# A change to a kernel

A Trainium2 kernel in raw Bass for eight cores. Each change is traced through the code before it is run; then its result is given, and at the end why.

## The inputs

From the reference program:

~~~python
D_MODEL = 1024
BATCH = 8
SEQ = 2048
DEPTH = 1
PLE_DIM = 256
D_FF = 2816
CONV_CH = 512
CONV_K = 3
SSM_WIDTH = 512
SSM_GROUP = 16
SSM_GROUPS = SSM_WIDTH // SSM_GROUP
SSM_STATE = 64
ALPHA = (2.0 * DEPTH) ** 0.25
BETA = (8.0 * DEPTH) ** -0.25
LN_EPS = 1e-5
IN_COLS = 3 * CONV_CH + SSM_WIDTH + 2 * D_MODEL
def setup_inputs(seed: int = 0) -> dict:
    key = jax.random.key(seed)
    ks = jax.random.split(key, 40)
    f32 = jnp.float32
    nrm = lambda k, shape, s: (jax.random.normal(k, shape, f32) * s)
    L = DEPTH
    def gain(k):
        return 1.0 + nrm(k, (L, D_MODEL), 0.01)
    def bias(k, n=D_MODEL):
        return nrm(k, (L, n), 0.01)
    n_idx = jnp.arange(SSM_STATE, dtype=f32)
    lam_re = -0.5 + nrm(ks[20], (L, SSM_GROUPS, SSM_STATE), 0.01)
    lam_im = math.pi * n_idx[None, None, :] + nrm(ks[21], (L, SSM_GROUPS, SSM_STATE), 0.01)
    log_step = jax.random.uniform(ks[22], (L, SSM_GROUPS), f32,
                                  math.log(0.001), math.log(0.1))
    return {
        "x": jax.random.normal(ks[0], (BATCH, SEQ, D_MODEL), f32),
        "p": jax.random.normal(ks[1], (DEPTH, BATCH, SEQ, PLE_DIM), f32),
        "ffn1_w_in": nrm(ks[2], (L, D_MODEL, 2 * D_FF), D_MODEL ** -0.5),
        "ffn1_w_out": nrm(ks[3], (L, D_FF, D_MODEL), BETA * D_FF ** -0.5),
        "ln1_g": gain(ks[4]),
        "ln1_b": bias(ks[5]),
        "mix_w_in": nrm(ks[6], (L, D_MODEL, IN_COLS), D_MODEL ** -0.5),
        "conv_w": nrm(ks[7], (L, CONV_K, CONV_CH), CONV_K ** -0.5),
        "conv_b": bias(ks[8], CONV_CH),
        "conv_w_out": nrm(ks[9], (L, CONV_CH, D_MODEL), BETA * CONV_CH ** -0.5),
        "ssm_lam_re": lam_re,
        "ssm_lam_im": lam_im,
        "ssm_log_step": log_step,
        "ssm_b_re": nrm(ks[23], (L, SSM_GROUPS, SSM_STATE, SSM_GROUP), (2.0 * SSM_GROUP) ** -0.5),
        "ssm_b_im": nrm(ks[24], (L, SSM_GROUPS, SSM_STATE, SSM_GROUP), (2.0 * SSM_GROUP) ** -0.5),
        "ssm_c_re": nrm(ks[25], (L, SSM_GROUPS, SSM_GROUP, SSM_STATE), (2.0 * SSM_STATE) ** -0.5),
        "ssm_c_im": nrm(ks[26], (L, SSM_GROUPS, SSM_GROUP, SSM_STATE), (2.0 * SSM_STATE) ** -0.5),
        "ssm_d": nrm(ks[27], (L, SSM_GROUPS, SSM_GROUP), 1.0),
        "ssm_w_glu": nrm(ks[28], (L, SSM_WIDTH, 2 * D_MODEL), BETA * SSM_WIDTH ** -0.5),
        "mix_w_out": nrm(ks[29], (L, D_MODEL, D_MODEL), BETA * D_MODEL ** -0.5),
        "ln2_g": gain(ks[10]),
        "ln2_b": bias(ks[11]),
        "ffn2_w_in": nrm(ks[12], (L, D_MODEL, 2 * D_FF), D_MODEL ** -0.5),
        "ffn2_w_out": nrm(ks[13], (L, D_FF, D_MODEL), BETA * D_FF ** -0.5),
        "ln3_g": gain(ks[14]),
        "ln3_b": bias(ks[15]),
        "ple_w_in": nrm(ks[16], (L, PLE_DIM, D_MODEL), BETA * PLE_DIM ** -0.5),
        "ple_w_gate": nrm(ks[17], (L, D_MODEL, D_MODEL), D_MODEL ** -0.5),
        "ln4_g": gain(ks[18]),
        "ln4_b": bias(ks[19]),
    }
~~~

## The kernel

This version passes the check below. Parts that the changes do not touch are left out, as marked.

~~~python
import math
from contextlib import ExitStack
import numpy as np
import concourse.bass as bass
import concourse.mybir as mybir
from concourse.bass_utils import run_bass_kernel_spmd
F32 = mybir.dt.float32
BF16 = mybir.dt.bfloat16
U8 = mybir.dt.uint8
AF = mybir.ActivationFunctionType
ALU = mybir.AluOpType
D = 1024
SEQ = 2048
DFF = 2816
NF = DFF // 128
NJ = NF // 2
PLE = 256
# ... lines 18 to 27 stand in the diff
KB = 1024
def chunk_of(k):
    return [i for i, (a, b) in enumerate(WCH) if a <= k < b][0]
def mixer_order():
    def cc(ct):
        return [("cc", ct, th) for th in range(2)]
    def cb(ct):
        return [("cb", ct, th) for th in range(2)]
    def gx(ft):
        return [("gx", ft, th) for th in range(2)]
    def gc(ft):
        return [("gc", ft, th) for th in range(2)]
    def su(a, b):
        return [("su", s) for s in range(a, b)]
    def half(th):
        return [("cc", 0, th), ("cc", 1, th)]
    out = half(0) + su(0, 4) + half(1) + su(4, 7) + cb(0) + su(7, 8) + [("ut", q) for q in range(4)]
    out += [("e", 0)] + cc(2) + cb(1) + gx(0) + [("e", 1)] + cc(3) + cb(2) + gx(1) + [("e", 2)] + cb(3) + [("e", 3)]
    out += gx(2) + gx(3) + gc(0) + gc(1) + gc(4) + gc(5) + gc(6) + gc(7) + [("y", 0), ("y", 1)] + gc(2)
    out += [("y", 2), ("y", 3)]
    out += gc(3) + [("st", kt) for kt in range(4)]
    for ft, th in MERGE:
# ... lines 50 to 67 stand in the diff
            if s > 0:
# ... lines 69 to 81 stand in the diff
        embed_at = {3: (0,), 4: (1,), 5: (2, 3), 6: (4,), 7: (5, 6)}
        for s in range(8):
            out.append(("o", m, 1, s))
            if s > 0:
# ... lines 86 to 92 stand in the diff
def banks_of_uses():
    out, last, seen, b = {}, {}, [0] * 8, 0
    for k in psum_order():
        n = 1 if k[0] in ONE_BANK or k[0] == "gc" and k[2] < PRE else 2
        if b + n > 8:
            b = 0
        out[k] = (b, seen[b], [p for p in {last[i]: 0 for i in range(b, b + n) if i in last}])
        seen[b] += 1
        last.update((i, k) for i in range(b, b + n))
        b = (b + n) % 8
    return out
BANKS = banks_of_uses()
def weight_order():
    out = []
    for m in range(2):
# ... lines 108 to 112 left out
        out += [(("cc", m, 0), c), (("su", m), a), (("cb", m), b), (("cc", m, 1), c)]
# ... lines 114 to 116 left out
        out += [(("pg", m, 0), c), (("pg", m, 1), b)]
# ... lines 118 to 122 left out
def last_use_of_weights(key):
# ... lines 124 to 127 left out
    if key[0] == "su":
        return ("su", key[1], 7)
# ... lines 130 to 135 left out
    return ("pg", key[1], 7)
LN_SEQ = [{"o": (k[1], 2 * k[-2]), "mo": (k[1], 1), "pe": (k[1], 3)}[k[0]] + (k[-1],)
          for k in psum_order() if k[0] in ("o", "mo", "pe")]
LN_N = {k: i for i, k in enumerate(LN_SEQ)}
def tile_no(m, ln, s):
    return LN_N[m, ln, s]
def build_program():
# ... lines 143 to 145 left out
        return nc.dram_tensor(name, list(shape), F32, kind="ExternalInput").ap()
# ... lines 147 to 150 left out
    wo_d = [din("ffn%d_w_out" % i, (128, NF, D)) for i in (1, 2)]
    lng_d = [din("ln%d_g" % i, (1, D)) for i in range(1, 5)]
    lnb_d = [din("ln%d_b" % i, (1, D)) for i in range(1, 5)]
# ... lines 154 to 167 left out
    OFF = {}
# ... lines 169 to 185 left out
    def misc(shape, dtype=F32):
        nonlocal mo
        n = 1
        for s in shape:
            n *= s
        v = view(mo, dtype, shape)
        mo = (mo + n * (4 if dtype == F32 else 2) + 63) // 64 * 64
        return v
# ... lines 194 to 197 left out
    H = view(R1o, BF16, [NF, 1024])
    WOUT = view(R2o, BF16, [NF, 1024])
    WS = [view(OFF["R3"] + 8 * KB * i, BF16, [4096]) for i in range(3)] + [view(R2o + 36 * KB, BF16, [4096])]
    WS8 = [w.rearrange("p (k c) -> p k c", k=8) for w in WS]
    TOEP = view(OFF["S5C"], BF16, [32, 128])
    PT = view(OFF["S5C"] + 8 * KB, BF16, [32, 2, 64])
    QB = view(OFF["S5C"] + 16 * KB, BF16, [16, 2, 128])
    CSP = view(OFF["S5C"], F32, [2, 16, 129])
    IDF = misc([128])
    IDB = misc([128], BF16)
    XBo = mo
    MASK4 = misc([512])
    PWR = misc([2, 16, 8])
    mo = max(mo, XBo + 4 * KB)
    XB = [view(XBo + 2 * KB * i, BF16, [1024]) for i in range(2)]
    CW = misc([4, 4])
    VH = misc([2, 4, 2])
    SC = misc([16, 2])
    RHO = misc([16])
    P128 = misc([2, 16])
    CT = misc([2, 16, 2])
    DSK = misc([32])
    LNS = [misc([6]) for _ in range(2)]
    HALFPI = misc([1])
    ZZ1o = mo
    SM = misc([22, 16])
    PW = misc([2, 16, 9])
    mo = ZZ1o + 4160
    TO = mo
    TMPA = [misc([512]) for _ in range(2)]
    EPS4 = misc([1])
    EPS1 = misc([1])
    EPS16 = misc([1])
    MHALF = misc([1])
    assert mo <= OFF["MISC"] + 16000
    GBs = view(OFF["GB"], F32, [6, 16, 16])
    PN = view(OFF["X"], F32, [16, 2, 128])
    QN = view(OFF["X"] + 16 * KB, F32, [16, 2, 128])
    PNB = view(OFF["X"] + 16 * KB, BF16, [16, 2, 128])
    TMASK = view(OFF["X"] + 24 * KB, F32, [2, 4, 128])
    TA = view(R2o, F32, [16, 128])
    (LR, LI, LS, DT, AA, TH, MAG, ZR, ZI, T1, T2, T3, T4,
     AR, DEN, WR, WI, ER, NI, IR, II) = [SM[:, i, :] for i in range(21)]
    CS = view(R1o, F32, [2, 16, 128])
    SU4 = view(R1o + 16 * KB, BF16, [32, 8, 16])
    UT = view(R1o + 24 * KB, BF16, [32, 128])
    V = view(R1o + 32 * KB, F32, [16, 2, 128])
    TR = [view(R1o + 48 * KB + 4 * KB * i, F32, [4, 2, 128]) for i in range(2)]
    SBF = view(R1o + 56 * KB, BF16, [16, 2, 128])
    CBZ = view(R1o + 64 * KB, BF16, [4, 1024])
# ... lines 248 to 256 left out
    HF = view(R1o, F32, [NF, 512])
    WPI, PTT = [H[:, 6:22, 128 * i:128 * i + 128].rearrange("p (k a) c -> p k a c", k=2) for i in range(2)]
    GB4 = [HF[:, 6:22, 64 * i:64 * i + 64] for i in (2, 3)]
    EEp = [view(ZZ1o, F32, [16, 64]), HF[:, 6:22, 256:320]]
# ... lines 261 to 263 left out
    PSALL = es.enter_context(nc.psum_tensor("psall", [128, 4096], F32))
    def bank(key, h=0):
        b = BANKS[key][0] + h
        return PSALL[:, 512 * b:512 * b + 512]
    def pair(key):
        b = BANKS[key][0]
        return PSALL[:, 512 * b:512 * b + 1024]
# ... lines 271 to 303 left out
    s_tm = sem("mixer_tmp")
    s_sbf = sem("sbf_done")
    s_silu = sem("silu_done")
    s_sig = sem("sigmoid_done")
    s_conv = sem("conv_done")
    s_z0 = sem("conv_first_term")
    def full(eng, key):
        eng.wait_ge(s_full, PSN[key] + 1)
    def free(ins, key):
        ins.then_inc(s_free[BANKS[key][0]], 1)
    def wait_freed(eng, key):
        eng.wait_ge(s_free[BANKS[key][0]], BANKS[key][1] + 1)
    x_v = x_d.rearrange("(m c s) d -> m c s d", m=2, s=8)
# ... lines 317 to 323 stand in the diff
        sp.wait_ge(s_pw, 1)
        sp.dma_start(out=cs_d, in_=CSP[:, :, :, 0:128]).then_inc(s_cs[0], 16)
        for m in range(2):
            for ln in range(3):
                if ln == 1:
                    if m == 0:
                        sp.wait_ge(s_cs[0], 16)
                    full(sp, ("o", m, 0, 7))
                    sp.dma_start(out=CS, in_=cs_d).then_inc(s_cs[1], 16)
                if ln == 1:
                    sp.wait_ge(s_tm, 16 * m + 4)
                elif ln == 2:
                    sp.wait_ge(s_y, tile_no(m, 1, 7) + 1)
                elif m == 1:
                    sp.wait_ge(s_y, tile_no(0, 2, 7) + 1)
                else:
                    sp.wait_ge(s_ptdv, 2)
                sp.dma_start(out=GB[:, 0, :], in_=lng_d[ln][0].partition_broadcast(128)).then_inc(s_gb, 16)
                sp.dma_start(out=GB[:, 1, :], in_=lnb_d[ln][0].partition_broadcast(128)).then_inc(s_gb, 16)
                if ln == 0:
                    if m == 0:
                        wait_freed(sp, ("tp", 3))
                    else:
                        full(sp, ("f", 1, 0, 8, 0))
                    for s in range(8):
                        if m == 1:
                            sp.wait_ge(s_out[s], 16)
                        sp.dma_start(out=X[:, s, :], in_=x_v[m, :, s, :]).then_inc(s_x[s], 16)
            for i, src in enumerate((lng_d[3], lnb_d[3])):
                full(sp, ("o", m, 1, 2 + i))
                sp.dma_start(out=GB4[i], in_=src[0].partition_broadcast(128).rearrange("p (a b) -> p a b", a=16)
                             ).then_inc(s_gb4, 16)
            for s in range(8):
                a = 0
                if m == 1 and s == 7:
                    a = 512
                    sp.wait_ge(s_last, 1)
                    sp.dma_start(out=o_v[m, :, s, 0:a], in_=X[:, s, 0:a]).then_inc(s_out[s], 16)
                sp.wait_ge(s_y, tile_no(m, 3, s) + 1)
                sp.dma_start(out=o_v[m, :, s, a:1024], in_=X[:, s, a:1024]).then_inc(s_out[s], 16)
        for s in range(8):
            sp.wait_ge(s_out[s], 32 if s < 7 else 48)
    def pool_program(pool):
        def load_f(m, st, j, halves=(0, 1)):
# ... lines 368 to 374 left out
        def load(key, src):
# ... lines 376 to 379 left out
            pool.dma_start(out=WS[i][:, 0:n], in_=src).then_inc(s_ws[i], 16)
# ... lines 381 to 383 left out
        def load_xt(m, th, a=0, b=512):
            pool.dma_start(out=XT[:, :, th * 512 + a:th * 512 + b],
                           in_=xt_d[m, th].rearrange("p (k c) -> p k c", k=8)[:, :, a:b]).then_inc(s_xt[th], 16)
        def rstd(m, ln, s):
            n = tile_no(m, ln, s)
# ... lines 389 to 392 left out
        for h, s_half in enumerate((s_xt[0], s_xt_k)):
# ... lines 394 to 405 left out
        for m in range(2):
            for st in range(2):
# ... lines 408 to 422 left out
                if st == 0:
                    load(("cc", m, 0), mcc_d[0])
                    load(("su", m), msu_d)
# ... lines 426 to 433 left out
                    pool.wait_ge(s_sbf, 4 * m + 4)
# ... lines 435 to 441 left out
            for hf in range(2):
                load(("pg", m, hf), pwg_d[hf])
            if m == 0:
                load_f(1, 0, 0)
            for _, ln, s in [k for k in LN_SEQ if k[0] == m and k[1] >= 2]:
                if ln == 2 and s == 0:
                    full(pool, ("o", m, 1, 0))
                    pool.dma_start(out=WPI, in_=pwi_d.rearrange("p (k a c) -> p k a c", k=2, a=8)).then_inc(s_wpi, 16)
                if ln == 2 and s == 1:
                    full(pool, ("o", m, 1, 1))
                    pool.dma_start(out=PTT, in_=pt_d[m].rearrange("p (k a c) -> p k a c", k=2, a=8)).then_inc(s_p, 16)
                if m == 0 and ln == 2 and s == 7:
                    full(pool, ("o", 0, 1, 7))
                    load_f(1, 0, 1)
                if m == 0 and ln == 3 and s == 3:
                    full(pool, ("pg", 0, 3))
                    load_xt(1, 0)
                if m == 0 and ln == 3 and s == 6:
                    full(pool, ("pg", 0, 6))
                    load_xt(1, 1, 0, 384)
                if m == 0 and ln == 3 and s == 7:
                    full(pool, ("pg", 0, 7))
# ... lines 464 to 466 left out
                rstd(m, ln, s)
    def pe_program(pe):
# ... lines 469 to 477 left out
        def transposes(m, ln, s):
            key = ("t", m, ln, s)
            pe.wait_ge(s_xb, 24 * m + 8 * (ln - 1) + s + 1)
            take(key)
            psb = bank(key).bitcast(BF16)
# ... lines 483 to 485 left out
        def ffn_unit(m, st, f, th):
# ... lines 487 to 497 left out
            for h in range(2):
                for k in range(8):
                    if (m, st, f, th, h, k) == (0, 0, 0, 0, 0, 4):
                        pe.wait_ge(s_xt_k, 16)
                    ins = pe.matmul(bank(key, h), lhsT=w[:, k, 128 * h:128 * h + 128], rhs=XT[:, k, th * 512:(th + 1) * 512],
                                    start=k == 0, stop=k == 7)
            ins.then_inc(s_full, 1)
        def ffn_out(m, st, s):
            key = ("o", m, st, s)
            take(key)
            for h in range(2):
                for k in range(NF):
# ... lines 510 to 513 left out
                    ins = pe.matmul(bank(key, h), lhsT=H[:, k, s * 128:(s + 1) * 128],
                                    rhs=WOUT[:, k, h * 512:(h + 1) * 512], start=k == 0, stop=k == NF - 1)
            ins.then_inc(s_full, 1)
        def tables_pt(q):
# ... lines 518 to 522 left out
            for i in range(8):
                gp, ri = 4 * q + i // 2, i % 2
                ins = pe.transpose(pair(("pt", q))[:, i * 128:(i + 1) * 128], PN[:, gp, ri, :], IDF)
            ins.then_inc(s_full, 1)
        def tables_tp(q):
# ... lines 528 to 530 left out
            for par in range(2):
                sl = slice(par * 64, (par + 1) * 64)
                for gpl in range(4):
                    gp = 4 * q + gpl
                    for ri in range(2):
                        ins = pe.matmul(bank(("tp", q), par)[:, gpl * 128:(gpl + 1) * 128], lhsT=PNB[sl, gp, ri, :],
                                        rhs=QB[sl, gp, ri, :], start=ri == 0, stop=ri == 1)
            ins.then_inc(s_full, 1)
        def mixer_use(m, key):
            kind, full_key = key[0], (key[0], m) + key[1:]
            b0 = bank(full_key, 0)
            b1 = bank(full_key, 1) if kind not in ONE_BANK and not (kind == "gc" and key[1] < PRE) else b0
            if kind == "su":
                s = key[1]
                w = WS8[weights(("su", m))]
# ... lines 546 to 550 left out
            elif kind == "cc":
# ... lines 552 to 557 left out
                for h in range(2):
                    c0 = 256 * h + (ct % 2) * 128
                    for k in range(8):
                        ins = pe.matmul(bank(full_key, h), lhsT=w[:, k, c0:c0 + 128],
# ... lines 562 to 569 left out
            elif kind == "ut":
                q = key[1]
                if q == 0:
                    for s in range(4, 8):
                        wait_freed(pe, ("su", m, s))
# ... lines 575 to 579 left out
            elif kind == "e":
# ... lines 581 to 583 left out
                for gpl in range(4):
                    for par in range(2):
                        g = 2 * (4 * q + gpl) + par
                        for ri in range(2):
                            c0 = gpl * 256 + ri * 128
                            ins = pe.matmul(pair(full_key)[par * 64:(par + 1) * 64, c0:c0 + 128],
                                            lhsT=PT[:, g, ri, :], rhs=UT[:, g, :], start=True, stop=True)
# ... lines 591 to 598 left out
            elif kind == "gc":
                ft, th = key[1:]
                hs = slice(th * 512, (th + 1) * 512)
                w = WS[weights(("gc", m, ft // 2))][:, 1536 * (ft % 2):1536 * (ft % 2) + 1536]
                wgc = w[:, 0:1024].rearrange("p (k c) -> p k c", k=8)
                wco = w[:, 1024:1536].rearrange("p (k c) -> p k c", k=4)
                if ft == 0 and th == 0:
                    for i in range(4):
                        wait_freed(pe, ("cb", m, 2 + i // 2, i % 2))
                take(full_key)
                if ft >= PRE:
                    for k in range(8):
                        pe.matmul(b0, lhsT=wgc[:, k, :], rhs=XT[:, k, hs], start=k == 0, stop=k == 7)
                for k in range(4):
                    ins = pe.matmul(b1, lhsT=wco[:, k, :], rhs=CBZ[:, k, hs], start=k == 0, stop=k == 3)
            elif kind == "y":
# ... lines 615 to 629 stand in the diff
                wait_freed(pe, ("y", m, kt))
                take(full_key)
                psb = b0.bitcast(BF16)
                for t in range(8):
                    ins = pe.transpose(psb[:, t * 128:(t + 1) * 128], STM[:, t, kt * 128:(kt + 1) * 128], IDB)
            elif kind == "gs":
                ft, th = key[1:]
                hs = slice(th * 512, (th + 1) * 512)
                w = WS[weights(("gs", m, ft // 2))][:, 2048 * (ft % 2):2048 * (ft % 2) + 2048]
                wgs = w[:, 0:1024].rearrange("p (k c) -> p k c", k=8)
                wgb = w[:, 1536:2048].rearrange("p (k c) -> p k c", k=4)
                take(full_key)
                for k in range(8):
                    pe.matmul(b0, lhsT=wgs[:, k, :], rhs=XT[:, k, hs], start=k == 0, stop=k == 7)
                if (ft, th) == MERGE[0]:
# ... lines 645 to 648 left out
            else:
                ft, th = key[1:]
                hs = slice(th * 512, (th + 1) * 512)
# ... lines 652 to 657 left out
        def mix_out(m, s):
# ... lines 659 to 664 left out
            for h in range(2):
                for k in range(8):
                    ins = pe.matmul(bank(key, h), lhsT=MG[:, k, s * 128:(s + 1) * 128],
                                    rhs=WMO[:, k, h * 512:(h + 1) * 512], start=k == 0, stop=k == 7)
            ins.then_inc(s_full, 1)
        def gate(m, s):
            key = ("pg", m, s)
            sl = [weights(("pg", m, 0)), weights(("pg", m, 1))]
            wait_freed(pe, ("t", m, 3, s))
            take(key)
            for hf in range(2):
                for k in range(8):
                    ins = pe.matmul(bank(key, hf), lhsT=XT[:, k, s * 128:(s + 1) * 128],
                                    rhs=WS8[sl[hf]][:, k, :], start=k == 0, stop=k == 7)
            ins.then_inc(s_full, 1)
        def embed(m, s):
            key = ("pe", m, s)
            if s == 0:
                pe.wait_ge(s_p, 16 * (m + 1))
                pe.wait_ge(s_wpi, 16 * (m + 1))
            take(key)
            for hf in range(2):
                for kt in range(2):
                    ins = pe.matmul(bank(key, hf).rearrange("p (a c) -> p a c", a=4), lhsT=PTT[:, kt, s, :],
                                    rhs=WPI[:, kt, 4 * hf:4 * hf + 4, :], start=kt == 0, stop=kt == 1)
            ins.then_inc(s_full, 1)
        for key in psum_order():
# ... lines 692 to 704 left out
            elif kind == "pg":
                gate(*key[1:])
            elif kind == "pe":
                embed(*key[1:])
            else:
                mixer_use(key[1], (kind,) + key[2:])
    def act_program(act):
        def evac_t(m, ln, s):
            key = ("t", m, ln, s)
            full(act, key)
            free(act.activation(out=XT[:, :, s * 128:(s + 1) * 128],
                                in_=bank(key).bitcast(BF16).rearrange("p (a b) -> p a b", a=8), func=AF.Copy), key)
        def square(m, l, s, src_key):
            n = tile_no(m, l, s)
            if src_key is None:
                act.wait_ge(s_z4, 8 * m + s + 1)
            else:
                wait_freed(act, src_key)
            if s >= 2 and l in (0, 2):
                full(act, ("t", m, l + 1, s - 2))
            x, unused = X[:, s, :], JUNK if l == 1 else XB[s % 2]
            if l == 3:
                x, unused = x.rearrange("p (a b) -> p a b", a=16), EEp[s % 2]
            act.activation(out=unused, in_=x, func=AF.Square, accum_out=LNS[n % 2][:, 4:5]).then_inc(s_sq, 1)
        def cast(m, l, s):
            n = tile_no(m, l, s)
            act.wait_ge(s_y, n + 1)
            act.activation(out=XB[s % 2], in_=X[:, s, :], func=AF.Copy).then_inc(s_xb, 1)
        def tables_pt(q):
# ... lines 734 to 737 left out
            for i in range(4):
                gp = 4 * q + i
                ins = act.activation(out=PT[:, 2 * gp:2 * gp + 2, :, :],
                                     in_=pair(key)[:, i * 256:(i + 1) * 256].rearrange(
                                         "p (ri par n) -> p par ri n", ri=2, par=2), func=AF.Copy)
            free(ins, key)
        def tables_cast(i):
            if i < 2:
                act.wait_ge(s_ptdv, 2)
                act.activation(out=QB[:, 8 * i:8 * i + 8], in_=QN[:, 8 * i:8 * i + 8], func=AF.Copy).then_inc(s_ptan, 1)
            else:
                act.wait_ge(s_ptan, 4)
                for h in range(2):
# ... lines 751 to 757 stand in the diff
            if m == 0 and st == 0 and u == 2:
                act.wait_ge(s_v, 2)
                act.activation(out=MAG, in_=AA, func=AF.Exp)
                act.activation(out=RHO, in_=AA, func=AF.Exp, scale=8.0)
                act.activation(out=ER, in_=AA, func=AF.Exp, scale=-8.0)
                act.activation(out=ZI, in_=TH, func=AF.Sin, scale=1.0 / 32)
                act.activation(out=ZR, in_=TH, func=AF.Sin, scale=1.0 / 32, bias=HALFPI).then_inc(s_ptan, 1)
# ... lines 765 to 771 stand in the diff
        def mixer_use(m, key):
            kind, full_key = key[0], (key[0], m) + key[1:]
            b0 = bank(full_key, 0)
            b1 = bank(full_key, 1) if kind not in ONE_BANK and not (kind == "gc" and key[1] < PRE) else b0
            if kind == "su":
                full(act, full_key)
                free(act.activation(out=SU4[:, :, key[1], :], in_=b0.rearrange("p (g j) -> p g j", g=32),
                                    func=AF.Copy), full_key)
            elif kind == "cc":
                ct, th = key[1:]
                full(act, full_key)
                if ct >= 1:
                    wait_freed(act, ("cc", m, ct - 1, th))
# ... lines 785 to 801 left out
            elif kind == "ut":
                q = key[1]
                full(act, full_key)
                free(act.activation(out=UT[:, 8 * q:8 * q + 8, :].rearrange("p a b -> p (a b)"),
# ... lines 806 to 818 left out
            elif kind == "y":
                q = key[1]
                full(act, full_key)
                if q == 0:
                    act.wait_ge(s_sbf, 4 * m + 4)
                for par in range(2):
                    ins = act.activation(
                        out=STM[:, :, 128 * q:128 * q + 128].rearrange("p t (g two i) -> p two g t i", two=2, i=16)[:, par],
                        in_=bank(full_key, par).rearrange("p (g t i) -> p g t i", g=4, t=8),
# ... lines 828 to 834 left out
            elif kind == "gs":
# ... lines 836 to 839 left out
                free(act.activation(out=MT[u % 2], in_=pair(full_key).rearrange("p (a b) -> p a b", a=2),
                                    func=AF.Tanh, scale=0.5), full_key)
        def gate(m, s):
            key = ("pg", m, s)
            full(act, key)
            if s >= 2:
                act.wait_ge(s_z4, 8 * m + s - 1)
                act.wait_ge(s_sq, tile_no(m, 3, s - 2) + 1)
            free(act.activation(out=EEp[s % 2], in_=pair(key).rearrange("p (a b) -> p a b", a=16), func=AF.Sigmoid), key)
        act.wait_ge(s_const, 2)
        for key in psum_order():
            kind = key[0]
            if kind == "f":
                ffn_unit(*key[1:])
            elif kind == "pt":
                tables_pt(key[1])
            elif kind == "o":
                m, st, s = key[1:]
                square(m, 2 * st, s, key)
                if s == 0:
                    cast(m, 2 * st, 0)
            elif kind == "t":
                m, ln, s = key[1:]
                evac_t(m, ln, s)
                if ln == 2:
                    if s < 4:
# ... lines 866 to 876 stand in the diff
                    square(m, 1, s, key)
# ... lines 878 to 885 stand in the diff
    def dve_program(dve):
        nv = 0
        def chain(ins):
            nonlocal nv
            ins.then_inc(s_v, 1)
            nv += 1
            dve.wait_ge(s_v, nv)
        def tt(o, a, b, op):
            chain(dve.tensor_tensor(o, a, b, op))
        def ts(o, a, s1, s2, op0, op1=None):
            if s2 is None:
                chain(dve.tensor_scalar(o, a, s1, None, op0))
            else:
# ... lines 899 to 905 stand in the diff
            if l == 3:
                x = x.rearrange("p (a b) -> p a b", a=16)
            gain, t = (GB[:, 0, :], T_LN[l][s % 2]) if l < 3 else (GB4[0], x)
            if l == 0:
                dve.wait_ge(s_x[s], 16 * (m + 1))
            if src_key is not None:
                full(dve, src_key)
            ins = dve.scalar_tensor_tensor(out=x, in0=x, scalar=scal, in1=src, op0=ALU.mult,
                                           op1=ALU.add, accum_out=st[:, 0:1])
            if src_key is None:
                ins.then_inc(s_z4, 1)
                dve.wait_ge(s_z4, 8 * m + s + 1)
            else:
                free(ins, src_key)
                wait_freed(dve, src_key)
            ts(st[:, 1:2], st[:, 0:1], -1.0 / 1024, None, ALU.mult)
            chain(dve.scalar_tensor_tensor(out=st[:, 2:3], in0=st[:, 1:2], scalar=st[:, 1:2], in1=eps, op0=ALU.mult,
                                           op1=ALU.subtract))
            def variance():
# ... lines 925 to 938 stand in the diff
            dve.wait_ge(s_rstd, n + 1)
            x = X[:, s, :]
            if l == 3:
                x = x.rearrange("p (a b) -> p a b", a=16)
            bias, t = (GB[:, 1, :], T_LN[l][s % 2]) if l < 3 else (GB4[1], x)
            if (m, l, s) == (1, 3, 7):
                dve.scalar_tensor_tensor(out=x[:, 0:8], in0=t[:, 0:8], scalar=LNS[n % 2][:, 5:6], in1=bias[:, 0:8],
                                         op0=ALU.mult, op1=ALU.add).then_inc(s_last, 1)
                x, t, bias = x[:, 8:16], t[:, 8:16], bias[:, 8:16]
            dve.scalar_tensor_tensor(out=x, in0=t, scalar=LNS[n % 2][:, 5:6], in1=bias,
                                     op0=ALU.mult, op1=ALU.add).then_inc(s_y, 1)
        def prologue():
            dve.wait_ge(s_ptan, 1)
            tt(AA, LR, DT, ALU.mult)
            tt(TH, LI, DT, ALU.mult)
            yield
            dve.wait_ge(s_ptan, 2)
            def square(n):
                for _ in range(n):
                    tt(T1, ZR, ZR, ALU.mult)
                    tt(T2, ZI, ZI, ALU.mult)
                    tt(T3, ZR, ZI, ALU.mult)
                    tt(ZR, T1, T2, ALU.subtract)
                    ts(ZI, T3, 2.0, None, ALU.mult)
# ... lines 963 to 982 left out
            for _ in range(2):
                square(2)
                yield
            square(1)
# ... lines 987 to 989 left out
            yield
# ... lines 991 to 993 left out
            yield
            doubling(PW, 2, TA[:, :, 0:2])
            yield
            doubling(PW, 4, TA[:, :, 0:4])
            yield
            for k in range(8):
                cp(PWR[:, :, :, 7 - k], PW[:, :, :, k])
            yield
            square(2)
            yield
            square(1)
            unit_length()
            yield
# ... lines 1007 to 1011 left out
            yield
            for n in (2, 4, 8, 16):
                doubling(CSP, n, TA[:, :, 0:n])
                yield
            doubling(CSP, 32, TA[:, :, 0:32])
            yield
            doubling(CSP, 64, TA[:, :, 0:64])
            dve.tensor_copy(P128, CSP[:, :, :, 128]).then_inc(s_pw, 1)
            yield
# ... lines 1021 to 1028 left out
            yield
# ... lines 1030 to 1041 left out
            yield
            cmul(BBr, BBi, Bre, Bim, wide(WR), wide(WI), TAs, TAs)
            yield
            def v4(ap):
                return ap.rearrange("p g (s j) -> p g s j", s=8)
            def pw_b(pw, ri):
                return pw[:, ri, :, :].unsqueeze(3).broadcast_to([128, 16, 8, 16])
            def bc_b(x):
                return x.unsqueeze(2).broadcast_to([128, 16, 8, 16])
            PNr, PNi = v4(PN[:, :, 0, :]), v4(PN[:, :, 1, :])
            QNr, QNi = v4(QN[:, :, 0, :]), v4(QN[:, :, 1, :])
            TA4 = v4(TA)
            PWQ = PW[:, :, :, 1:9]
            tt(PNr, pw_b(PWR, 0), bc_b(BBr), ALU.mult)
            yield
            tt(TA4, pw_b(PWR, 1), bc_b(BBi), ALU.mult)
            yield
            tt(PNr, PNr, TA4, ALU.subtract)
            yield
            tt(PNi, pw_b(PWR, 0), bc_b(BBi), ALU.mult)
            yield
            tt(TA4, pw_b(PWR, 1), bc_b(BBr), ALU.mult)
# ... lines 1064 to 1069 stand in the diff
            yield
            tt(TA4, pw_b(PWQ, 1), bc_b(BBi), ALU.mult)
            yield
            tt(QNr, QNr, TA4, ALU.subtract)
            yield
            tt(QNi, pw_b(PWQ, 1), bc_b(BBr), ALU.mult)
            yield
            tt(TA4, pw_b(PWQ, 0), bc_b(BBi), ALU.mult)
            yield
            dve.scalar_tensor_tensor(out=QNi, in0=QNi, scalar=-1.0, in1=TA4, op0=ALU.mult,
                                     op1=ALU.subtract).then_inc(s_ptdv, 1)
        def tables_tp(q):
            key = ("tp", q)
            full(dve, key)
            msk = MASK4.rearrange("p (a b) -> p a b", a=4).unsqueeze(1).broadcast_to([128, 2, 4, 128])
            tt(TMASK, pair(key).rearrange("p (a b c) -> p a b c", a=2, b=4), msk, ALU.mult)
            for gpl in range(4):
                for par in range(2):
                    g = 2 * (4 * q + gpl) + par
                    ins = dve.scalar_tensor_tensor(out=TOEP[:, g, :], in0=IDF, scalar=DSK[:, g:g + 1],
                                                   in1=TMASK[:, par, gpl, :], op0=ALU.mult, op1=ALU.add)
            free(ins, key)
# ... lines 1092 to 1098 stand in the diff
            free(dve.tensor_tensor(H[:, f, th * 512:(th + 1) * 512], TMPA[u % 2], bank(key, 1), ALU.mult), key)
            if m == 0 and st == 0:
                next(steps, None)
                if u == PT_AFTER[0]:
                    assert next(steps, "end") == "end"
        def rotate_in(m, q):
            key = ("e", m, q)
            g4 = slice(4 * q, 4 * q + 4)
            cr = CS[:, 0, g4, :].unsqueeze(2).broadcast_to([128, 4, 2, 128])
            ci = CS[:, 1, g4, :].unsqueeze(2).broadcast_to([128, 4, 2, 128])
            e = pair(key).rearrange("p (g r b) -> p g r b", g=4, r=2)
            full(dve, key)
            if q == 0:
                dve.wait_ge(s_cs[1], 16 * (m + 1))
# ... lines 1113 to 1117 left out
            for gp in range(4 * q, 4 * q + 4):
                for ri in range(2):
                    ins = dve.tensor_tensor_scan(V[:, gp, ri, :], V[:, gp, ri, :], RHO[:, gp:gp + 1].broadcast_to([128, 128]),
                                                 SC[:, gp, ri:ri + 1], ALU.add, ALU.mult)
            chain(ins)
        def rotate_out(m, q):
            g4 = slice(4 * q, 4 * q + 4)
# ... lines 1125 to 1130 left out
            cp(SBF[:, g4, :, 0], SC[:, g4, :])
            tt(SBF[:, g4, 0, 1:128], t0[:, :, 0, :], t1[:, :, 1, :], ALU.subtract)
            dve.tensor_tensor(SBF[:, g4, 1, 1:128], t0[:, :, 1, :], t1[:, :, 0, :], ALU.add).then_inc(s_sbf, 1)
            dve.wait_ge(s_sbf, 4 * m + q + 1)
# ... lines 1135 to 1148 left out
        def mixer_use(m, key):
            kind, full_key = key[0], (key[0], m) + key[1:]
            b0 = bank(full_key, 0)
            b1 = bank(full_key, 1) if kind not in ONE_BANK and not (kind == "gc" and key[1] < PRE) else b0
# ... lines 1153 to 1184 left out
            elif kind == "st" and key[1] % 2 == 1:
                full(dve, full_key)
                if key[1] == 1:
                    full(dve, ("y", m, 3))
                free(dve.tensor_copy(ST_[:, key[1], :], b0.bitcast(BF16)), full_key)
            elif kind == "ga":
                ft, th = key[1:]
                t2, t3 = MT[MERGE_N[ft, th] % 2][:, 0, :], MT[MERGE_N[ft, th] % 2][:, 1, :]
                wait_freed(dve, ("gs", m, ft, th))
                full(dve, full_key)
                free(dve.scalar_tensor_tensor(out=t3, in0=t3, scalar=1.0, in1=b0, op0=ALU.add, op1=ALU.mult), full_key)
                wait_freed(dve, full_key)
                chain(dve.scalar_tensor_tensor(out=t2, in0=t2, scalar=1.0, in1=t3, op0=ALU.add, op1=ALU.mult))
                m1 = M1[ft][:, th * 512:(th + 1) * 512]
# ... lines 1199 to 1211 stand in the diff
        dve.memset(HALFPI, math.pi / 2)
        dve.memset(EPS4, 4 * EPS)
        dve.memset(EPS1, EPS)
        dve.memset(EPS16, 16 * EPS)
        dve.memset(MHALF, -0.5)
        dve.memset(VH, 0.0)
        dve.memset(SC, 0.0).then_inc(s_const, 1)
        dve.wait_ge(s_idf, 2)
        dve.tensor_copy(IDB, IDF).then_inc(s_const, 1)
        for key in psum_order():
            kind = key[0]
            if kind == "f":
                ffn_unit(*key[1:])
            elif kind == "tp":
                tables_tp(key[1])
            elif kind == "o":
                m, st, s = key[1:]
                ln_sum(m, 2 * st, s, pair(key), key, 2 * ALPHA, EPS4)
                if behind is not None:
                    ln_out(*behind)
                behind = None
                ln_out(m, 2 * st, s)
# ... lines 1234 to 1244 stand in the diff
                    behind = None
            elif kind not in ("pt", "t", "pg"):
                mixer_use(key[1], (kind,) + key[2:])
    sp_program(nc.sync)
    pool_program(nc.gpsimd)
    pe_program(nc.tensor)
    act_program(nc.scalar)
    dve_program(nc.vector)
    es.close()
    return nc
_NC_CACHE = {}
def kernel(**inputs):
    if "nc" not in _NC_CACHE:
# ... lines 1258 to 1261 left out
    def rows(a):
# ... lines 1263 to 1269 left out
    for i in (1, 2):
        wi = rows(f["ffn%d_w_in" % i]).reshape(128, 8, 2, NJ, 2, 128)
        shared["ffn%d_w_in" % i] = flat(wi.transpose(3, 0, 4, 1, 2, 5), 2)
        shared["ffn%d_w_out" % i] = np.ascontiguousarray(rows(f["ffn%d_w_out" % i]))
    for i in range(1, 5):
        shared["ln%d_g" % i] = f["ln%d_g" % i].reshape(1, -1)
        shared["ln%d_b" % i] = f["ln%d_b" % i].reshape(1, -1)
    mwi, glu, cwo = rows(f["mix_w_in"]), rows(f["ssm_w_glu"]), rows(f["conv_w_out"])
# ... lines 1278 to 1285 left out
    shared["mix_w_out"] = np.ascontiguousarray(rows(f["mix_w_out"]))
    shared["ple_w_gate"] = flat(rows(f["ple_w_gate"]).reshape(128, 8, 2, 512).transpose(2, 0, 1, 3), 2)
    shared["ple_w_in"] = flat(rows(f["ple_w_in"]), 1)
# ... lines 1289 to 1296 left out
    for c in range(NCORES):
# ... lines 1298 to 1303 left out
        in_maps.append(d)
    res = run_bass_kernel_spmd(nc, in_maps, core_ids=list(range(NCORES)))
    return np.stack([np.asarray(r["out"], dtype=np.float32) for r in res.results], axis=0)
~~~

## The check

Each version is built for the chip and then run in the instruction-level simulator with its race detector on. The run must end, and the outputs must be finite and agree with the reference within bounds. A version can fail by a data race, a semaphore race, a deadlock, NaN or inf, wrong values, a read of memory that it has not written, or a refusal by the build. The simulator fills memory that was never written with NaN and refuses most reads of bytes that still belong to an earlier tile.

## Change 1, to the kernel above

~~~diff
--- before.py
+++ after.py
@@ -18,10 +18,11 @@
 ALPHA = 2.0 ** 0.25
 EPS = 1e-5
 NCORES = 8
-PT_AFTER = (31, 32, 33, 34)
+PT_AFTER = (32, 33, 34, 35)
 CAST_AFTER = (33, 34, 35)
-TP_AFTER = (36, 38, 40, 42)
+TP_AFTER = (37, 39, 41, 42)
 PRE = 4
+CAST_BEHIND = {0: 3, 1: 4, 2: 5, 4: 6, 5: 7}
 MERGE = [(ft, th) for ft in (2, 3, 0, 1, 4, 5, 6, 7) for th in range(2)]
 MERGE_N = {u: i for i, u in enumerate(MERGE)}
 WCH = [(0, 6), (6, 12), (12, 17), (17, 22)]
@@ -50,18 +51,21 @@
         out += [("gs", ft, th), ("ga", ft, th)]
     return out
 CCN = {k[1:]: i for i, k in enumerate([k for k in mixer_order() if k[0] == "cc"])}
-UNITS = [(f, th) for th in range(2) for f in range(4)] + [(f, th) for f in range(4, NF) for th in range(2)]
-UN = {u: i for i, u in enumerate(UNITS)}
+def units(m, st):
+    n = 4 if (m, st) == (0, 0) else 5
+    return [(f, th) for th in range(2) for f in range(n)] + [(f, th) for f in range(n, NF) for th in range(2)]
+UNITS = {(m, st): units(m, st) for m in range(2) for st in range(2)}
+UN = {(m, st) + u: i for m, st in UNITS for i, u in enumerate(UNITS[m, st])}
 def psum_order():
     out = []
     def unit(m, st, i):
-        out.append(("f", m, st) + UNITS[i])
+        out.append(("f", m, st) + UNITS[m, st][i])
         if m == 0 and st == 0 and i in PT_AFTER:
             out.append(("pt", PT_AFTER.index(i)))
         if m == 0 and st == 0 and i in TP_AFTER:
             out.append(("tp", TP_AFTER.index(i)))
     for m in range(2):
-        for i in range(len(UNITS)):
+        for i in range(2 * NF):
             unit(m, 0, i)
         for s in range(8):
             out.append(("o", m, 0, s))
@@ -69,13 +73,13 @@
                 out.append(("t", m, 1, s - 1))
         for k in mixer_order():
             out.append((k[0], m) + k[1:])
-            if k == ("su", 3):
+            if k == ("su", 1):
                 out.append(("t", m, 1, 7))
         for s in range(8):
             out.append(("mo", m, s))
             if 3 <= s < 7:
                 out.append(("t", m, 2, s - 3))
-        for i in range(len(UNITS)):
+        for i in range(2 * NF):
             unit(m, 1, i)
             if i < 4:
                 out.append(("t", m, 2, 4 + i))
@@ -86,7 +90,7 @@
                 out.append(("t", m, 3, s - 1))
             for e in embed_at.get(s, ()):
                 out += [("pg", m, e), ("pe", m, e)]
-        out += [("t", m, 3, 7), ("pg", m, 7), ("pe", m, 7)]
+        out[-1:] = [("t", m, 3, 7), ("pe", m, 6), ("pg", m, 7), ("pe", m, 7)]
     return out
 PSN = {k: i for i, k in enumerate(psum_order())}
 ONE_BANK = ("su", "cb", "ut", "st", "gx", "ga", "t")
@@ -317,7 +321,7 @@
     o_v = out_d.rearrange("(m c s) d -> m c s d", m=2, s=8)
     def sp_program(sp):
         sp.dma_start(out=SM[:, 0:3, :].rearrange("p a b -> p (a b)"), in_=lam_d).then_inc(s_par, 16)
-        full(sp, ("f", 0, 0) + UNITS[3])
+        full(sp, ("f", 0, 0) + UNITS[0, 0][3])
         sp.dma_start(out=GBs[:, 0:4, :, :].rearrange("p a b c -> p (a b c)"), in_=bc_d).then_inc(s_bc, 16)
         sp.dma_start(out=DSK, in_=dsk_d).then_inc(s_bc, 16)
         sp.dma_start(out=CW.rearrange("p a b -> p (a b)"), in_=cw_d).then_inc(s_bc, 16)
@@ -615,15 +619,17 @@
                 q = key[1]
                 pe.wait_ge(s_sbf, 4 * m + q + 1)
                 take(full_key)
-                for par in range(2):
-                    sl = slice(par * 64, (par + 1) * 64)
-                    for gpl in range(4):
-                        gp = 4 * q + gpl
-                        g = 2 * gp + par
-                        o = bank(full_key, par)[:, gpl * 128:(gpl + 1) * 128]
-                        pe.matmul(o, lhsT=UT[:, g, :], rhs=TOEP[:, g, :], start=True, stop=False)
-                        for ri in range(2):
-                            ins = pe.matmul(o, lhsT=SBF[sl, gp, ri, :], rhs=QB[sl, gp, ri, :],
+                rows = [slice(0, 64), slice(64, 128)]
+                for gpl in range(4):
+                    gp = 4 * q + gpl
+                    o = [bank(full_key, par)[:, gpl * 128:(gpl + 1) * 128] for par in range(2)]
+                    for i in range(2):
+                        for par in range(2):
+                            g, sl = 2 * gp + par, rows[i ^ par]
+                            pe.matmul(o[par], lhsT=UT[sl, g, :], rhs=TOEP[sl, g, :], start=i == 0, stop=False)
+                    for ri in range(2):
+                        for par in range(2):
+                            ins = pe.matmul(o[par], lhsT=SBF[rows[par], gp, ri, :], rhs=QB[rows[par], gp, ri, :],
                                             start=False, stop=ri == 1)
             elif kind == "st":
                 kt = key[1]
@@ -751,7 +757,7 @@
                     ins = act.activation(out=PNB[:, 8 * h:8 * h + 8], in_=PN[:, 8 * h:8 * h + 8], func=AF.Copy)
                 ins.then_inc(s_ptan, 1)
         def ffn_unit(m, st, f, th):
-            u = UN[f, th]
+            u = UN[m, st, f, th]
             if m == 0 and st == 0 and u == 1:
                 act.wait_ge(s_par, 16)
                 act.activation(out=DT, in_=LS, func=AF.Exp).then_inc(s_ptan, 1)
@@ -765,7 +771,7 @@
             key = ("f", m, st, f, th)
             full(act, key)
             if u >= 2:
-                wait_freed(act, ("f", m, st) + UNITS[u - 2])
+                wait_freed(act, ("f", m, st) + UNITS[m, st][u - 2])
             act.activation(out=TMPA[u % 2], in_=bank(key, 0), func=AF.Silu).then_inc(s_silu, 1)
             if m == 0 and st == 0 and u in CAST_AFTER:
                 tables_cast(CAST_AFTER.index(u))
@@ -866,11 +872,10 @@
                         square(m, 1, s + 3, ("mo", m, s + 3))
                     if s < 6:
                         cast(m, 1, s + 2)
-                elif s < 7:
+                elif s < (2 if ln == 3 else 7):
                     cast(m, ln - 1, s + 1)
-                elif ln == 3:
-                    square(m, 3, 5, None)
-                    square(m, 3, 6, None)
+                elif ln == 3 and s == 7:
+                    gate(m, 6)
             elif kind == "mo":
                 m, s = key[1:]
                 if s < 3 or s == 7:
@@ -878,8 +883,12 @@
                 if s in (1, 2):
                     cast(m, 1, s - 1)
             elif kind == "pg":
-                gate(*key[1:])
-            elif kind == "pe" and key[2] not in (5, 6):
+                m, s = key[1:]
+                if s != 6:
+                    gate(m, s)
+                if s in CAST_BEHIND:
+                    cast(m, 2, CAST_BEHIND[s])
+            elif kind == "pe":
                 square(key[1], 3, key[2], None)
             elif kind != "tp":
                 mixer_use(key[1], (kind,) + key[2:])
@@ -899,7 +908,7 @@
                 chain(dve.tensor_scalar(o, a, s1, s2, op0, op1))
         def cp(o, a):
             chain(dve.tensor_copy(o, a))
-        def ln_sum(m, l, s, src, src_key, scal, eps):
+        def ln_sum(m, l, s, src, src_key, scal, eps, before=None):
             n = tile_no(m, l, s)
             st = LNS[n % 2]
             x = X[:, s, :]
@@ -925,14 +934,16 @@
                 dve.wait_ge(s_sq, n + 1)
                 dve.scalar_tensor_tensor(out=st[:, 3:4], in0=st[:, 4:5], scalar=1.0 / 1024, in1=st[:, 2:3],
                                          op0=ALU.mult, op1=ALU.subtract).then_inc(s_var, 1)
-            if l == 3:
+            if before is not None:
+                ln_out(*before)
+            if l in (1, 3):
                 variance()
             if s == 0 and l < 3:
                 dve.wait_ge(s_gb, 32 * (3 * m + l + 1))
             elif s == 0:
                 dve.wait_ge(s_gb4, 32 * (m + 1))
             chain(dve.scalar_tensor_tensor(out=t, in0=x, scalar=st[:, 1:2], in1=gain, op0=ALU.add, op1=ALU.mult))
-            if l < 3:
+            if l in (0, 2):
                 variance()
         def ln_out(m, l, s):
             n = tile_no(m, l, s)
@@ -1064,6 +1075,7 @@
             yield
             dve.tensor_tensor(PNi, PNi, TA4, ALU.add).then_inc(s_ptdv, 1)
             dve.wait_ge(s_ptdv, 1)
+            yield
             cmul(BBr, BBi, Cre, Cim, wide(IR), wide(II), TAs, TAs)
             yield
             tt(QNr, pw_b(PWQ, 0), bc_b(BBr), ALU.mult)
@@ -1092,7 +1104,7 @@
             wait_freed(dve, key)
         steps = prologue()
         def ffn_unit(m, st, f, th):
-            u = UN[f, th]
+            u = UN[m, st, f, th]
             key = ("f", m, st, f, th)
             full(dve, key)
             dve.wait_ge(s_silu, (2 * m + st) * 44 + 8 * (m + st) + u + 1)
@@ -1199,13 +1211,13 @@
                 wait_freed(dve, ("gc", m, ft, th))
                 dve.scalar_tensor_tensor(out=MG[:, ft, th * 512:(th + 1) * 512], in0=m1, scalar=2.0, in1=t2,
                                          op0=ALU.mult, op1=ALU.add).then_inc(s_tm, 1)
-        def embed(m, s):
+        def embed(m, s, before):
             key = ("pe", m, s)
             full(dve, key)
             wait_freed(dve, ("pg", m, s))
             free(dve.tensor_tensor(EEp[s % 2], pair(key).rearrange("p (a b) -> p a b", a=16), EEp[s % 2], ALU.mult), key)
             wait_freed(dve, key)
-            ln_sum(m, 3, s, EEp[s % 2], None, ALPHA, EPS1)
+            ln_sum(m, 3, s, EEp[s % 2], None, ALPHA, EPS1, before)
         behind = None
         dve.memset(IDF, 1.0)
         dve.memset(MASK4, 1.0)
@@ -1234,11 +1246,9 @@
             elif kind in ("mo", "pe"):
                 m, s = key[1:]
                 if kind == "mo":
-                    ln_sum(m, 1, s, pair(key), key, 4 * ALPHA, EPS16)
+                    ln_sum(m, 1, s, pair(key), key, 4 * ALPHA, EPS16, behind)
                 else:
-                    embed(m, s)
-                if behind is not None:
-                    ln_out(*behind)
+                    embed(m, s, behind)
                 behind = (m, 1 if kind == "mo" else 3, s)
                 if s == 7:
                     ln_out(*behind)
~~~

### Trace

1. The diff, in its own order.
 - Constants: `PT_AFTER` becomes 32..35, `TP_AFTER` becomes 37, 39, 41, 42, and `CAST_BEHIND` is new.
 - `UNITS` and `UN` are keyed by `(m, st)`; all stages except (0,0) do five f before the second half.
 - `("t", m, 1, 7)` moves from behind su 3 to behind su 1.
 - The tail becomes `pg6, t7, pe6, pg7, pe7`.
 - SP names `UNITS[0, 0][3]`.
 - "y" on TensorE splits the UT/TOEP product into 64-row halves and alternates two banks.
 - ACT: ln 3 casts 3..7 move behind gates, gate 6 goes behind t7, and squares 5 and 6 go to their own pe.
 - DVE: `ln_out(*before)` moves inside `ln_sum`; l = 1 takes its variance before `t`.
 - The prologue gets one more `yield`.

2. Prologue count. DVE calls `next(steps, None)` once per unit, and at `u == PT_AFTER[0]` asserts that the generator has ended. Before, units 0..31 made 32 calls, so at most 32 yields existed. Now 33 calls meet at most 33 yields. The assertion holds.

3. Tables. Does a later prologue leave pt or the casts early? Counting back from the final `QNi`, the `s_ptdv` increment on `PNi` is eight yields earlier, so PN exists well before pt 0, behind unit 32. `tables_cast(0)` runs on ACT at u = 33 with `act.wait_ge(s_ptdv, 2)`. DVE gives that by u = 32, needing only silu 32, which ACT has issued. PNB overlays QN; `act.wait_ge(s_ptan, 4)` (DT, ZR, two QB casts) orders its write behind both reads. Tp 0 follows unit 37, PNB is cast at u = 35: no cycle. Tp 3 stays behind unit 42, so `wait_freed(sp, ("tp", 3))` still protects X. The Pool wait that keeps WOUT off TA is in left-out lines.

4. Unit order. With n = 5 the list is f0..f4 th0, f0..f4 th1, f5 th0, f5 th1, and so on; 10 + 2·17 = 44, equal to `range(2 * NF)`. ACT's `u - 2`, `TMPA[u % 2]` and the DVE base `(2 * m + st) * 44 + 8 * (m + st)` use the same u, so s_silu counts agree. Does f4 th0 at index 4 find its weights? Pair j = 2 must load before pair 0's last use at index 6, so three live slots are needed. WS has four, but the slot letters for "f" are left out. The printed `("cc", m, 0), c`, then a, then b, fit a rotation of three after eleven pairs, which puts j = 2 apart from j = 0 and 1. No printed line contradicts this. For st = 1 the transposes t 2,4..7 stand behind units 0..3, ahead of the first th1 unit, now at index 5. H rows 6..21, which hold WPI, GB4 and `EEp[1]`, are still first written at index 12.

5. t 1,7 behind su 1. ACT casts tile 7 at t 1,6, which precedes the mixer, so the transpose waits only for LN output made at `("o", m, 0, 7)`. The cc uses of th 0 and su 0..3 need tiles 0..3; half(1) still comes later. BANKS is recomputed from this order, and `take` uses it. Closed.

6. The tail order is o3, t2, pg0, pe0, o4, t3, pg1, pe1, o5, t4, pg2, pe2, pg3, pe3, o6, t5, pg4, pe4, o7, t6, pg5, pe5, pg6, t7, pe6, pg7, pe7. ACT casts 0 at o0, 1 at t0, 2 at t1, then 3, 4, 5, 6, 7 behind gates 0, 1, 2, 4, 5. Each precedes its transpose: cast 3 before t3, cast 7 before t7. The s_xb counts stay in order 0..7.

7. XB reuse: can cast 4 overwrite XB[0] before t2 read it? `square(m, 2, 4)` writes it earlier and waits `full(act, ("t", m, l + 1, s - 2))`, that is t2. Cast 7 is likewise behind square 7, which waits for t5. The cast's s_y wait follows its own square through s_sq and s_rstd. No hole.

8. Gate 6 behind t7: is there a circle? PE issues pg6 after t6 is freed; t7 needs cast 7, issued on ACT at pg5. Then ACT evacuates t7 and runs gate 6, with s_z4 at 8m+5 and square (3,4) done. DVE's embed 6 waits pg6 freed, which follows. pg6, t7 and pe6 take 2 + 1 + 2 banks in succession, so t7 and pe6 cannot need pg6's bank. Squares run at pe0..pe7 in LN_SEQ order, so the s_sq counts match. EEp[0] for gate 6 is free by `act.wait_ge(s_sq, tile_no(m, 3, s - 2) + 1)`. Pool waits pg6 full before rstd (3,6) and pg7 full before rstd (3,7); neither depends on that rstd.

9. `ln_out` inside `ln_sum`. At mo3, DVE does the sum, `ln_out(1,2)`, then variance 3, which waits for square 3. ACT issues that square at t 2,0, needing cast (1,0) from mo1 and PE's transpose behind mo3. ACT then casts tile 2, whose s_y was issued before the variance wait. The old order waited longer, so nothing circles. At pe7 the sequence is s_z4, `ln_out(3,6)`, variance 7; rstd (3,6) has its s_var already. After an "o", `behind` is None, so s_y keeps LN order. LNS uses n % 2 and the pending tile is n - 1, the other parity.

10. l = 1 variance before `t`: it reads st[:, 4:5] and st[:, 2:3], the latter chained. `t` reads x and st[:, 1:2], also chained. `T_LN[l][s % 2]` differs from the pending tile's. For l = 3, x is overwritten in place only after the s_sq wait, as before.

11. "y". For one gpl the issues are (rows 0, bank 0), (rows 64, bank 1), (64, 0), (0, 1), then twice (0, 0), (64, 1). Par 0 covers rows 0-63 then 64-127, par 1 the reverse, so K sums to 128. `start=i == 0` clears only that par's bank; earlier gpl columns there are finished and lose only bits, so values survive, as the Trainium skill says of first_mm.

12. Row tiles in one bank. The PSUM page of the Trainium skill warns that different row tiles must not write one bank at the same time. Can (64, 0) overlap (0, 0)? It shares rows with (64, 1), so it streams after that one, which starts no earlier than (0, 0) and has the same 128 columns. The same holds for (0, 1) after (64, 1), and for the next (0, 0), which follows (0, 1), itself started no earlier than (64, 0). The TensorE page of the Trainium skill has matmuls starting and ending in program order. No overlap of the streams follows, though margins at the edges are thin. The final `ins` is ri 1, par 1, gpl 3, the last matmul, so the increment covers both banks. The operands start at partitions 0 and 64, as SBF and QB already did.

13. Weighing: the riskiest access is the alternating row-half accumulation in "y", closed by `rows[i ^ par]` with in-order matmuls. Next is the early need for pair 2 of the weights, whose slot lines are unseen. Semaphore counts, XB, EEp and banks close. The forecast is a pass, with residual risk of a bank conflict or a weight-slot deadlock.

Verdict before the run: it passes the check (chance of passing: 79 in 100).

### Result

The version failed with a data race.

~~~text
PsumBankConflict: PSUM bank conflict (core 0): PE WRITE(psall) and the earlier PE WRITE(psall) both use PSUM bank 2, partitions 0-31, and nothing orders them: the earlier instruction is PE instruction #1745 and engine PE is only synchronized with PE instructions through #1708. PSUM collision: two Tensor Engine matmuls from different row tiles (stationary operands at SBUF partitions 0 and 64, tiling mode 64x128) write the same PSUM bank quadrant (partitions 0-127 and 0-127) without ordering. The PE array runs different row tiles of one tiling mode concurrently; on trn2 this is NRT error 1004 (PSUM_COLLISION) at 4 or more fp32 columns per matmul and silently wrong sums at 1-2 columns.
Prior Instruction I-2588 :  PE Matmult out=[dt.float32@psall_set+1024:[[4096, 128], [1, 128]]] in=[dt.bfloat16@arena_set+86016:[[106304, 64], [1, 128]], dt.bfloat16@arena_set+40960:[[106304, 64], [1, 128]]] start_tensor_calc=True stop_tensor_calc=False tile_size=(64, 128) tile_position=(0, 0) 
Current Instruction I-2590 :  PE Matmult out=[dt.float32@psall_set+1024:[[4096, 128], [1, 128]]] in=[dt.bfloat16@arena_set+6889472:[[106304, 64], [1, 128]], dt.bfloat16@arena_set+6844416:[[106304, 64], [1, 128]]] start_tensor_calc=False stop_tensor_calc=False tile_size=(64, 128) tile_position=(64, 0) 
~~~

## Trying a fix

The message puts prior I-2588 at row position 0 and current I-2590 at row 64, both 64x128 tiles on psall columns 1024 to 1151, which is bank 2. These are par 0 of the UT/TOEP product at gpl 0: `rows[i ^ par]` gives rows 0-63 at i = 0 and rows 64-127 at i = 1, with one par 1 matmul between them. Queue order and shared rows, on which step 12 leans, are not synchronization between row tiles. Par 1 makes the same slip the other way round, before its own SBF matmuls at row 64. A repair can keep each bank to one 64-row position. One 128-row UT/TOEP matmul per bank and `gpl` leaves each bank a single 64-row position, as before the change, and needs no wait. The SBF product can keep alternating, since par 0 stays on rows 0-63 and par 1 on rows 64-127.

~~~diff
--- before.py
+++ after.py
@@ -624,8 +624,7 @@
                     gp = 4 * q + gpl
                     o = [bank(full_key, par)[:, gpl * 128:(gpl + 1) * 128] for par in range(2)]
-                    for i in range(2):
-                        for par in range(2):
-                            g, sl = 2 * gp + par, rows[i ^ par]
-                            pe.matmul(o[par], lhsT=UT[sl, g, :], rhs=TOEP[sl, g, :], start=i == 0, stop=False)
+                    for par in range(2):
+                        g = 2 * gp + par
+                        pe.matmul(o[par], lhsT=UT[:, g, :], rhs=TOEP[:, g, :], start=True, stop=False)
                     for ri in range(2):
                         for par in range(2):
~~~

Each bank of a "y" use now receives 128-row matmuls and a single 64-row position, the mix that the passing kernel had. Every `start=True` comes before its own two SBF matmuls, and the columns whose bits it clears are finished. The last matmul is unchanged, so the completion count stands. The remaining risk is a fault later in the run that this one hid: weight slots with five leading f, or the reordered tail of gates and squares. Chance of passing: 84 in 100.

The patched version passed the check.

The pass confirms that no bank of a "y" use meets two row tiles of one tiling mode without ordering, and that nothing behind this fault fails the check; the patched version was not run on a chip. The patch cures the fault. It gives up the 64-row split of the UT/TOEP product and keeps the alternation of the two banks, in the SBF product too. No other printed place needs the same repair.

## Why change 1 failed

Two matmuls from different row tiles of one tiling mode may not write one PSUM bank quadrant unless a wait or an explicit drain stands between them. The PSUM page of the Trainium skill leaves that ordering to software.

In the passing kernel `lhsT=UT[:, g, :]` used all 128 rows, and each bank took its half-row matmuls from one half only.

On the chip the risk is a failed run: the PSUM page records error 1004 measured for two row tiles of one tiling mode at 4 or more fp32 columns; here there are 128. How far these particular streams would overlap on the chip was not measured.

The trace in hindsight. Step 12 went wrong. It asked the right question, "Can (64, 0) overlap (0, 0)?", and cited the rule, then closed it because the intervening matmul shares rows and matmuls start and end in program order. In-order starts do not keep two streams apart: the TensorE page of the Trainium skill gives starts about 4 ns apart for different row tiles. The step also leaned on an inferred queue behind (64, 1) and admitted that "margins at the edges are thin". That chain is an argument about timing, and no `wait_ge` stands inside the loop over `gpl`. The sequence in step 11 already showed bank 0 written from rows 0-63 and rows 64-127. Step 13 named this access as the riskiest and accepted it. The weight-slot doubt of step 4 touched lines that the patched version leaves alone, and that version passed. Step 3 also miscounts: from the `s_ptdv` increment on `PNi` to the final `QNi` the changed prologue has seven yields, not eight, and its conclusion does not depend on the difference.

To carry over. When a TensorE change splits a contraction into partition halves or smaller row tiles, list for each PSUM bank which row tile each matmul comes from; two different ones of one tiling mode on one bank quadrant need a wait or an explicit drain between them, since in-order issue and completion do not keep their writes apart.
